# A change to a kernel

A Trainium2 kernel in Tile. Each change is traced through the code before it is run; then its result is given, and at the end why.

## The inputs

From the reference program:

~~~python
D_MODEL = 1024
BATCH = 1
SEQ = 1024
DEPTH = 1
CHUNK = 64
CONV_CH = D_MODEL // 2
CONV_WIDTH = 31
RET_HEADS = 8
RET_DV = (D_MODEL // 2) // RET_HEADS
RET_DK = RET_DV // 2
D_MIX = CONV_CH + RET_HEADS * RET_DV
N_MEM = 256
XATTN_HEADS = 4
XATTN_HEAD_DIM = D_MODEL // XATTN_HEADS
D_FF = 4 * D_MODEL
ROPE_BASE = 10000.0
EPS = 1e-6
IN_SPLITS = (CONV_CH, CONV_CH, RET_HEADS * RET_DK, RET_HEADS * RET_DK, RET_HEADS * RET_DV, RET_HEADS * RET_DV)
D_IN = sum(IN_SPLITS)
GRID_W = 64
CTX_LEN = 256
N_HEADS = 8
N_KV_HEADS = 2
HEAD_DIM = 64
GQA_GROUP = N_HEADS // N_KV_HEADS
ATT_WIDTH = N_HEADS * HEAD_DIM
KV_WIDTH = N_KV_HEADS * HEAD_DIM
CONV_WIDTH_2 = D_MODEL - ATT_WIDTH
CONV_GROUPS = 8
CONV_K = 3
WINDOW = 128
BLOCK = 128
ROPE_THETA = 10000.0
N_EXPERTS = 16
EC_CAPACITY_FACTOR = 2
D_EXPERT = 1024
IN_WIDTH = ATT_WIDTH + 2 * KV_WIDTH + 3 * CONV_WIDTH_2
_drawn_inputs = setup_inputs
def setup_inputs(seed=0):
    out = dict(first_inputs(seed))
    for name, value in second_inputs(seed + 1).items():
        if name != "x":
            out[name + "_2"] = value
    return out
def setup_inputs(seed=0):
    import zlib
    import numpy as np
    out = dict(_drawn_inputs(seed))
    spreads = {}
    factors = {'norm_mix_w': 2.868,
     'conv_b': 3.204,
     'conv_ln_w': 5.297,
     'conv_ln_b': 6.616,
     'ret_gn_w': 6.232,
     'norm_xattn_w': 8.0,
     'norm_mem_w': 8.0,
     'norm_mlp_w': 3.073,
     'ctx_2': 3.867,
     'b_ada_2': 4.615,
     'sink_2': 8.0,
     'g_ffn_2': 3.066}
    for name, (base, spread) in spreads.items():
        noise = np.random.default_rng([zlib.crc32(name.encode()), seed]).standard_normal(out[name].shape)
        drawn = base * np.exp(spread * noise) if base else spread * noise
        out[name] = __import__('jax').numpy.asarray(drawn.astype(out[name].dtype))
    for name, factor in factors.items():
        out[name] = (out[name] * factor).astype(out[name].dtype)
    return out
~~~

## The kernel

This version passes the check below. Parts that the changes do not touch are left out, as marked.

~~~python
import math
from contextlib import ExitStack
import numpy as np
import concourse.bass as bass
import concourse.tile as tile
from concourse import mybir
from concourse._compat import with_exitstack
F32 = mybir.dt.float32
F32R = mybir.dt.float32r
BF = mybir.dt.bfloat16
I32 = mybir.dt.int32
U32 = mybir.dt.uint32
AF = mybir.ActivationFunctionType
OP = mybir.AluOpType
AX = mybir.AxisListType
EPS = 1e-6
MLP_CHUNKS = [2, 2] + [4] * 7
D = 1024
S = 1024
HALF = 512
NEG = -1.0e30
INV_FREQ = [1.0, 0.5623413324356079, 0.3162277638912201, 0.17782793939113617,
            0.10000000149011612, 0.05623413249850273, 0.03162277489900589,
            0.017782794311642647, 0.009999999776482582, 0.005623413249850273,
            0.003162277629598975, 0.0017782794311642647, 0.0010000000474974513,
            0.000562341301701963, 0.0003162277571391314, 0.00017782794020604342]
@with_exitstack
def tile_kernel(ctx: ExitStack, tc: tile.TileContext, d, out, stop=None, dbg=None):
    nc = tc.nc
    pe, act, dve, pool = nc.tensor, nc.scalar, nc.vector, nc.gpsimd
    cst = ctx.enter_context(tc.tile_pool(name="cst", bufs=1))
    ty = ctx.enter_context(tc.tile_pool(name="ty", bufs=1))
    sb = ctx.enter_context(tc.tile_pool(name="sb", bufs=1))
    psum = ExitStack()
    ps = [psum.enter_context(tc.tile_pool(name="psA", bufs=1, space=bass.MemoryType.PSUM))]
    def new_psum(name):
        psum.close()
        ps[0] = psum.enter_context(tc.tile_pool(name=name, bufs=1, space=bass.MemoryType.PSUM))
    ctx.callback(psum.close)
    dr = ctx.enter_context(tc.tile_pool(name="dr", bufs=1, space=bass.MemoryType.DRAM))
    cnt = [0]
    def nm(s):
        cnt[0] += 1
        return f"{s}_{cnt[0]}"
    def R(i, shape, dt=F32, name="r"):
        return sb.tile(shape, dt, tag=f"R{i}", bufs=1, name=nm(name))
    def T(i, shape, dt=F32, name="t"):
        return sb.tile(shape, dt, tag=f"T{i}", bufs=1, name=nm(name))
    def B(i, name="b"):
        return ps[0].tile([128, 512], F32, tag=f"B{i}", bufs=1, name=nm(name))
    class Ring:
        def __init__(self, items):
            self.items, self.n = list(items), 0
        def __call__(self):
            self.n += 1
            return self.items[(self.n - 1) % len(self.items)]
    tn = {}
    ty.tile([128, 72], F32, name="pad")
    def tiny(shape, role=None, ring=32):
        n = tn.get(role, 0)
        tn[role] = n + 1
        return ty.tile(shape, F32, tag=f"y{role or ''}{n % ring}", bufs=1, name=nm("y"))
    cst.tile([128, 16], F32, name="pad")
    ident = cst.tile([128, 128], F32, name="ident")
    with tc.high_priority(offset=3900):
        nc.sync.dma_start(ident, d["ident"])
    small = cst.tile([128, 216], F32, name="small")
    with tc.high_priority(offset=3890):
        nc.sync.dma_start(small, d["small"])
    kc = cst.tile([128, 40], F32, name="kc")
# ... lines 71 to 80 left out
    invf = kc[:, 22:38]
    def bcast(t, src, n):
        nc.sync.dma_start(t, bass.AP(tensor=src.tensor, offset=src.offset, ap=[[0, 128], [1, n]]))
        return t
    def bc(i, src, n=1024):
        return bcast(R(i, [128, n], name="bc"), src, n)
    def split(hi, lo, src):
        act.activation(hi, src, AF.Copy)
        dve.tensor_sub(lo, src, hi.bitcast(F32))
    raw_ring = [Ring([("raw", i) for i in range(3)])]
    w_ring = [Ring(range(5))]
    def raw_unit(src):
        pre, i = raw_ring[0]()
        raw = sb.tile([128, 1024], F32, tag=f"{pre}{i}", bufs=1, name=nm("raw"))
        nc.sync.dma_start(raw, src)
        return raw
    def wunits(src, i0, n, ahead=1500):
        res = []
        with tc.high_priority(offset=ahead):
            for u in range(i0, i0 + n):
                raw = raw_unit(src[u])
                w = sb.tile([128, 2, 1024], F32R, tag=f"W{w_ring[0]()}", bufs=1, name=nm("w"))
                split(w[:, 0, :], w[:, 1, :], raw)
                res.append(w)
        return res
    def mm3(out_, l, r, first, last):
        pe.matmul(out_, l[0], r[0], start=first, stop=False)
        pe.matmul(out_, l[0], r[1], start=False, stop=False)
        pe.matmul(out_, l[1], r[0], start=False, stop=last)
    def tm_part(p, lhs, units, k0, first, last):
        n = 2 * len(units)
        for k in range(n):
            w = units[k // 2]
            o = (k % 2) * 512
            mm3(p, lhs(k0 + k), (w[:, 0, o:o + 512], w[:, 1, o:o + 512]), first and k == 0, last and k == n - 1)
    def tm_block(p, lhs, units):
        tm_part(p, lhs, units, 0, True, True)
    def fm_block(p, unit, rhs, n=512):
        for k in range(8):
            mm3(p[:, :n], (unit[:, 0, k * 128:(k + 1) * 128], unit[:, 1, k * 128:(k + 1) * 128]),
                rhs(k), k == 0, k == 7)
    def rsqrt_of(ss, scale, n=1, eps=EPS):
        v = tiny([128, n])
        dve.tensor_scalar(v, ss, scale, eps, op0=OP.mult, op1=OP.add)
        s = tiny([128, n])
        act.activation(s, v, AF.Sqrt)
# ... lines 127 to 130 left out
        dve.tensor_mul(a, a, v)
        dve.tensor_scalar(a, a, -0.5, 1.5, op0=OP.mult, op1=OP.add)
        r2 = tiny([128, n])
        dve.tensor_mul(r2, r, a)
        return r2
    junk = cst.tile([128, 1024], BF, name="junk")
    def sumsq(x):
        ss = tiny([128, 1])
        act.activation(junk, x, AF.Square, accum_out=ss)
        return ss
    def row_rstd(x):
        return rsqrt_of(sumsq(x), 1.0 / D)
    def unit_rows(x):
        dve.tensor_scalar(x, x, row_rstd(x), None, op0=OP.mult)
        return x
    junk2 = T(6, [128, 1024], BF, name="junk2")
    def unit_tiles(xs):
        n = len(xs)
        ss = tiny([128, n])
        for j, x in enumerate(xs):
            if j % 2 == 0:
                act.activation(junk, x, AF.Square, accum_out=ss[:, j:j + 1])
            else:
                dve.tensor_tensor_reduce(out=junk2, in0=x, in1=x, op0=OP.mult, op1=OP.add, scale=1.0, scalar=0.0,
                                         accum_out=ss[:, j:j + 1])
        r = rsqrt_of(ss, 1.0 / D, n)
        for j, x in enumerate(xs):
            if j % 2 == 0:
                dve.tensor_scalar(x, x, r[:, j:j + 1], None, op0=OP.mult)
            else:
                act.activation(x, x, AF.Copy, scale=r[:, j:j + 1])
        return xs
    def scaled(dst, x, r, gain):
        dve.scalar_tensor_tensor(dst, x, r, gain, op0=OP.mult, op1=OP.mult)
        return dst
    tmod = Ring([4, 5, 7])
    def evac_split(hi, lo, p, gain=None, shift=None):
# ... lines 168 to 170 left out
        elif shift is None:
            act.activation(hi, p, AF.Copy, scale=gain)
            dve.scalar_tensor_tensor(lo, p, gain, hi.bitcast(F32), op0=OP.mult, op1=OP.subtract)
        else:
            n = p.shape[-1]
            f = T(tmod(), [128, n], name="mod")
# ... lines 177 to 179 left out
    def col(c, k):
        return None if c is None else c[:, k:k + 1]
    def to_fm(xs, regs, banks, name="hT", gain=None, shift=None):
        res = []
        for k, reg in enumerate(regs):
            p = B(banks(), "ptT")
            for j, x in enumerate(xs):
                pe.transpose(p[:, j * 128:(j + 1) * 128], x[:, k * 128:(k + 1) * 128], ident)
            h = R(reg, [128, 2, 512], F32R, name=name)
            evac_split(h[:, 0, :], h[:, 1, :], p, col(gain, k), col(shift, k))
            res.append(h)
        return res
    def fm_pairs(xs, regs, banks, gain, shift=None):
        res = []
        for kp in range(4):
            p = B(banks(), "ptP")
            for kk in range(2):
                for j, x in enumerate(xs):
                    o = kk * 256 + j * 128
                    k = 2 * kp + kk
# ... lines 200 to 202 left out
            for kk in range(2):
                k = 2 * kp + kk
                evac_split(h[:, kk, 0, :], h[:, kk, 1, :], p3[:, kk, :], col(gain, k), col(shift, k))
            res.append(h)
        return res
    def pair_rhs(hP, sl):
        def f(k):
            h = hP[k // 2]
            return (h[:, k % 2, 0, sl], h[:, k % 2, 1, sl])
        return f
    def fm_one(x, regs, banks, parts=(0, 1), res=None, gain=None, shift=None):
        res = {} if res is None else res
        for kp in parts:
            p = B(banks(), "pt1")
# ... lines 217 to 220 left out
            if gain is None:
                evac_split(h[:, 0, :], h[:, 1, :], p)
            else:
                f = T(tmod(), [128, 512], name="mod")
                for kk in range(4):
# ... lines 226 to 230 left out
        def f(k):
            h = res[k // 4]
            o = (k % 4) * 128
            return (h[:, 0, o:o + 128], h[:, 1, o:o + 128])
        return f, res
    def tile_of(hT, t):
        half, j = divmod(t, 4)
        def f(k):
            h = hT[half][k]
            return (h[:, 0, j * 128:(j + 1) * 128], h[:, 1, j * 128:(j + 1) * 128])
        return f
    def half_of(hT, half):
        def f(k):
            h = hT[half][k]
            return (h[:, 0, :], h[:, 1, :])
        return f
    def rows(t, n=1):
        return slice(t * 128, (t + n) * 128)
    def dbg_store(name, ap, src):
        if dbg is not None and name in dbg:
            nc.gpsimd.dma_start(dbg[name][ap], src)
    def load(t, src):
        nc.sync.dma_start(t, src)
        return t
    def store(dst, t):
        nc.sync.dma_start(dst, t)
    def dram(shape, name, dt=F32):
        return dr.tile(shape, dt, name=name)
    H = {0: list(range(0, 8)), 1: list(range(8, 16))}
# ... lines 260 to 263 left out
    warm = tiny([128, 1])
    with tc.high_priority(offset=4500):
        dve.memset(warm, 1.0)
        act.activation(warm, warm, AF.Sqrt)
    for half in range(2):
        with tc.high_priority(offset=4000 if half == 0 else 0):
            xs = [load(R([17, 18, 19, 20, 24, 25, 26, 27][half * 4 + j], [128, 1024], name="x"), x_d[rows(half * 4 + j), :])
                  for j in range(4)]
# ... lines 272 to 274 left out
    pos_i = cst.tile([128, 8], I32, name="pos_i")
    load(pos_i, d["positions"])
    posf = cst.tile([128, 8], F32, name="posf")
# ... lines 278 to 282 left out
    TWO_PI = 2 * math.pi
# ... lines 284 to 286 left out
    MAGIC = 12582912.0
    def turns(k, a, unit):
        dve.tensor_scalar(k, a, 1.0 / (TWO_PI * unit), MAGIC, op0=OP.mult, op1=OP.add)
        dve.tensor_scalar(k, k, MAGIC, unit, op0=OP.subtract, op1=OP.mult)
    def less(a, k, c):
        dve.scalar_tensor_tensor(a, k, -c, a, op0=OP.mult, op1=OP.add)
    turns(k1, ang, 1024.0)
    less(ang, k1, C1)
# ... lines 295 to 299 left out
    less(ang, k2, C3)
    dve.tensor_scalar(a2_, ang, math.pi / 2, None, op0=OP.add)
    turns(k2, a2_, 1.0)
    less(a2_, k2, C1)
# ... lines 304 to 313 left out
    for c in range(4):
        ub, ua = wunits(d["w_in_fm"], 2 * c, 2)
        for half in range(2):
            sl = slice(half * HALF, (half + 1) * HALF)
            p = B(pm(), "cb")
            fm_block(p, ub, half_of(hT, half))
            sg = T(tr(), [128, 512], name="sg")
            act.activation(sg, p, AF.Sigmoid)
            p = B(pm(), "ca")
            fm_block(p, ua, half_of(hT, half))
            uh = T(tr2(), [128, 512], name="uh")
            dve.tensor_mul(uh, p, sg)
            store(u_d[c][:, sl], uh)
    with tc.high_priority(offset=-3000):
        for c in range(4):
            uc = load(R(17 + c % 2, [128, 1024], name="u"), u_d[c])
            yc = R(19 + c % 2, [128, 1024], name="y")
            dve.tensor_scalar(yc, uc, convw[:, c, 30:31], convb[:, c:c + 1], op0=OP.mult, op1=OP.add)
            for s in range(1, 31):
                dve.scalar_tensor_tensor(yc[:, s:], uc[:, :1024 - s], convw[:, c, 30 - s:31 - s], yc[:, s:],
                                         op0=OP.mult, op1=OP.add)
            store(y_d[c], yc)
    qr_d = [dram([128, 2, 512], f"qr_{t}") for t in range(8)]
    v_d = [dram([128, 512], f"v_{t}") for t in range(8)]
    yr_d = [dram([128, 512], f"yr_{t}") for t in range(8)]
    uni = wunits(d["w_in_tm"], 4, 4)
    for t in range(8):
        p = B(pm(), "qk")
        tm_block(p, tile_of(hT, t), uni)
        r2 = T(tr(), [128, 512], name="qkr")
        dst = r2.rearrange("p (g h f) -> p g h f", g=16, h=2)
        pv = p.rearrange("p (g h f) -> p (g h) f", g=16, h=2)
        A = T(4 + 2 * (t % 2), [128, 512], name="rotA")
# ... lines 347 to 351 left out
        A = A.rearrange("p (g h f) -> p g h f", g=16, h=2)
# ... lines 353 to 355 left out
        store(qr_d[t][:, 0, :], r2)
    uni = wunits(d["w_in_tm"], 8, 4)
    pv_ring = Ring([0, 1])
    uv = uni
    def v_tile(t):
        p = B(pv_ring(), "v")
        tm_block(p, tile_of(hT, t), uv)
        r2 = T(tr2(), [128, 512], name="vt")
        act.activation(r2, p, AF.Copy)
        store(v_d[t], r2)
    M = load(R(21, [128, 8, 128], name="M"), d["decay"].rearrange("p (h i) -> p h i", h=8))
# ... lines 367 to 370 left out
    def retention(t):
        if t == 0:
            dve.memset(qbd, 0.0)
            qkTs.append(R(6, [128, 2, 512], name="qkT"))
            dve.memset(kvm, 0.0)
        qr = load(R(4 + t % 2, [128, 2, 512], name="qr"), qr_d[t])
# ... lines 377 to 383 left out
        for hh in range(4):
            hs = slice(32 * hh, 32 * hh + 32)
            act.activation(qbd[hs, :, hh, :], p[hs, 0:256].rearrange("p (b i) -> p b i", b=2), AF.Copy)
        PT = []
        for b in range(2):
            p = B(3 + b, "sc")
            pe.matmul(p, qkT[:, (2 + b) * 128:(3 + b) * 128], qbd[:, b].rearrange("p h i -> p (h i)"), start=True, stop=True)
            pf = T(2 + b, [128, 512], name="pf")
            dve.tensor_mul(pf, p, M[:, 4 * b:4 * b + 4, :].rearrange("p h i -> p (h i)"))
            PT.append(pf)
        yF = T(4, [128, 4, 128], name="yF")
        for b in range(2):
            p = B(3 + b, "yin")
            for q in range(2):
                ps_ = slice(q * 256, (q + 1) * 256)
                pe.matmul(p[:, ps_], vt[:, rows(2 * b + q)], PT[b][:, ps_], start=True, stop=True)
            pv = p.rearrange("p (q h i) -> p q h i", q=2, h=2)
            for r in range(2):
# ... lines 402 to 407 left out
        if t > 0:
            px = B(5, "yx")
            for b in range(2):
                ss = slice(b * 256, (b + 1) * 256)
                pe.matmul(px[:, ss], qkT[:, rows(b)], St[:, ss], start=True, stop=True)
            yx = T(6, [128, 8, 64], name="yx")
            dve.tensor_mul(yx, px.rearrange("p (h e) -> p h e", h=8), xi[:, :, None].to_broadcast([128, 8, 64]))
            dve.tensor_add(yt, p3, yx)
        else:
            dve.tensor_copy(yt, p3)
        if t < 7:
# ... lines 419 to 423 left out
            for b in range(2):
                vs = slice(b * 256, (b + 1) * 256)
                pe.matmul(p[:, vs], kzf[:, rows(b)], vt[:, vs], start=True, stop=True)
            p4 = p.rearrange("p (b h e) -> p b h e", b=2, h=4)
            for hh in range(4):
                hs = slice(32 * hh, 32 * hh + 32)
                act.activation(kvm[hs, :, hh, :], p4[hs, :, hh, :], AF.Copy)
            if t == 0:
                dve.tensor_copy(St, kvm.rearrange("p b h e -> p (b h e)"))
            else:
                for b in range(2):
                    vs = slice(b * 256, (b + 1) * 256)
                    dve.scalar_tensor_tensor(St[:, vs], St[:, vs], g128[:, b:b + 1], kvm[:, b].rearrange("p h e -> p (h e)"),
                                             op0=OP.mult, op1=OP.add)
        st = tiny([128, 8, 6], "bst", 1)
        with tc.high_priority(offset=200):
            mv = tiny([128, 8, 2], "bmv", 2)
            for h in range(8):
# ... lines 442 to 450 left out
    for t in range(8):
        v_tile(t)
    ug = wunits(d["w_in_tm"], 0, 4)
    def rg_tile(t):
        p = B(pv_ring(), "rg")
        tm_block(p, tile_of(hT, t), ug)
        r2 = T(tr2(), [128, 512], name="rg")
        act.activation(r2, p, AF.Silu)
        store(qr_d[t][:, 1, :], r2)
# ... lines 460 to 466 left out
    H = {0: [0, 1, 2, 3, 8, 9, 10, 11], 1: [4, 5, 6, 7, 12, 13, 14, 15]}
    ptl = Ring([6, 7])
    zr = Ring([0, 1, 2, 3])
    def merged_ret(half):
        yr = [R(17 + 2 * half + i, [128, 2, 512], name="yr") for i in range(2)]
        for j in range(4):
            load(yr[j // 2][:, j % 2, :], yr_d[half * 4 + j])
        return to_fm([yr[j // 2][:, j % 2, :] for j in range(4)], H[half][:4], ptl, name="mT", gain=g_ret)
    def merged_conv(half):
        hs = slice(half * HALF, (half + 1) * HALF)
        yh = [R(17 + i, [128, 2, 512], name="yh") for i in range(2)]
        for c in range(4):
            load(yh[c // 2][:, c % 2, :], y_d[c][:, hs])
        zs = []
        for j in range(4):
# ... lines 482 to 490 left out
            dve.tensor_scalar(z, p, mv[:, 0:1], r, op0=OP.subtract, op1=OP.mult)
            zs.append(z)
        con = []
        for c in range(4):
# ... lines 495 to 499 left out
            m = R(H[half][4 + c], [128, 2, 512], F32R, name="mT")
            split(m[:, 0, :], m[:, 1, :], f)
            con.append(m)
        return con
    con = [merged_conv(half) for half in range(2)]
# ... lines 505 to 507 left out
    for h in range(4):
        uni = wunits(d["xk_fm"], 2 * h, 2)
        p = B(pmem(), "km")
        for b in range(2):
            fm_block(p[:, b * 256:(b + 1) * 256], uni[b], pair_rhs(memT, slice(0, 256)), n=256)
        kt = R(24 + h, [128, 2, 512], F32R, name="Kt")
        evac_split(kt[:, 0, :], kt[:, 1, :], p)
        Kt.append(kt)
    for nb in range(2):
        uni = wunits(d["xv_tm"], 4 * nb, 4)
        for j in range(2):
            p = B(pmem(), "vm")
            tm_block(p, pair_rhs(memT, rows(j)), uni)
            vt = R(28 + 2 * nb + j, [128, 2, 512], F32R, name="Vt")
            evac_split(vt[:, 0, :], vt[:, 1, :], p)
            Vt[j, nb] = vt
    ret.append(merged_ret(1))
    mT = {half: con[half] + ret[half] for half in range(2)}
    hxT = Ring([4, 5, 6, 7])
    def add_out(src, units_src, act_T, tiles, dst_d, name, hxr):
        for nb in range(2):
            uni = wunits(units_src, 4 * nb, 4)
            cs = slice(nb * 512, (nb + 1) * 512)
            for t in tiles:
                x = load(hxr(), src[rows(t), cs])
                p = B(pm(), "wo")
                tm_block(p, tile_of(act_T, t), uni)
                dve.tensor_add(x, p, x)
                store(dst_d[rows(t), cs], x)
                dbg_store(name, (rows(t), cs), x)
    def hx_place():
        return T(hxT(), [128, 512], name="hx")
    def normed(src, half, g, regs, hregs, name):
        xs = []
        for j in range(4):
            x = load(R(regs[j], [128, 1024], name="hin"), src[rows(half * 4 + j), :])
            xs.append(unit_rows(x))
        return to_fm(xs, hregs, pt, name=name, gain=g)
    h1_d = dram([1024, 1024], "h1_d")
    h2_d = dram([1024, 1024], "h2_d")
    HIN = [17, 18, 19, 20]
# ... lines 549 to 553 left out
    def xattn(half):
        oT = []
        for h in range(4):
            uni = wunits(d["xq_fm"], 2 * h, 2)
            qT = []
            for b in range(2):
                p = B(pm(), "q")
                fm_block(p, uni[b], half_of(hq, half))
                q = R([16, 22][b], [128, 2, 512], F32R, name="qT")
                evac_split(q[:, 0, :], q[:, 1, :], p)
                qT.append(q)
            Ps = []
            for jp in range(2):
                p = B(pt(), "sc")
                for jj in range(2):
                    js = rows(2 * jp + jj)
                    for b in range(2):
                        ks = slice(b * 256, (b + 1) * 256)
                        mm3(p[:, jj * 256:(jj + 1) * 256], (qT[b][:, 0, js], qT[b][:, 1, js]),
                            (Kt[h][:, 0, ks], Kt[h][:, 1, ks]), b == 0, b == 1)
                mx = tiny([128, 2])
# ... lines 575 to 578 left out
                P = T(Pring(), [128, 2, 256], name="P")
# ... lines 580 to 585 left out
                for jj in range(2):
                    dve.tensor_scalar(P[:, jj, :], P[:, jj, :], rs[:, jj:jj + 1], None, op0=OP.mult)
                    Ps.append(P[:, jj, :])
            PT = []
            for m in range(2):
                p = B(pt(), "PT")
                for j in range(4):
                    pe.transpose(p[:, rows(j)], Ps[j][:, rows(m)], ident)
                pr = R([21, 23][m], [128, 2, 512], F32R, name="PT")
                evac_split(pr[:, 0, :], pr[:, 1, :], p)
                PT.append(pr)
            for b in range(2):
                p = B(pm(), "o")
                nb, c0 = divmod(h * 256 + b * 128, 512)
                for m in range(2):
                    vt = Vt[m, nb]
                    mm3(p, (vt[:, 0, c0:c0 + 128], vt[:, 1, c0:c0 + 128]), (PT[m][:, 0, :], PT[m][:, 1, :]),
                        m == 0, m == 1)
                o = R(H[1][2 * h + b], [128, 2, 512], F32R, name="oT")
                evac_split(o[:, 0, :], o[:, 1, :], p)
                oT.append(o)
        return {half: oT}
    oT = xattn(0)
    hq[1] = normed(h1_d, 1, g_x, HIN, H[0], "hq")
    add_out(h1_d, d["xo_tm"], oT, range(4), h2_d, "h2", hx_place)
    oT = xattn(1)
    hm = {}
    hm[0] = normed(h2_d, 0, g_mlp, HIN, H[0], "hm")
    add_out(h1_d, d["xo_tm"], oT, range(4, 8), h2_d, "h2", hx_place)
    hm[1] = normed(h2_d, 1, g_mlp, HIN, H[1], "hm")
    acc = [load(R(24 + t, [128, 1024], name="acc"), h2_d[rows(t), :]) for t in range(8)]
    mod_d = dram([4, 1024], "mod_d")
    mws = T(8, [128, 512], name="mws")
    mjunk = mws[:, 0:256].bitcast(BF)
    mpart = mws[:, 256:384].rearrange("p (h n) -> p h n", h=2)
    crow = {}
    for o in range(2):
        for h in range(2):
            c = bcast(T(4 + 2 * o + h, [128, 512], name="crow"), d["c_rows"][o, h * 512:(h + 1) * 512], 512)
            act.activation(c, c, AF.Silu)
            crow[o, h] = c
    def mod_blocks(b0, n):
        for b in range(b0, b0 + n):
            raw = load(R(32, [128, 1024], name="wada"), d["w_ada"][b])
            for o in range(2 if b < 16 else 1):
                for h in range(2):
                    dve.tensor_tensor_reduce(out=mjunk, in0=raw[:, h * 512:(h + 1) * 512], in1=crow[o, h],
                                             op0=OP.mult, op1=OP.add, scale=1.0, scalar=0.0,
                                             accum_out=mpart[:, h, 48 * o + b:48 * o + b + 1])
    rr = Ring([0, 1])
    rv = Ring([2, 3])
    UT = {0: [16, 21, 22, 23], 1: [17, 18, 19, 20]}
    ch0 = 0
    for ch, fbs in enumerate(MLP_CHUNKS):
        uT = {0: [], 1: []}
        for fb in range(fbs):
            uni = wunits(d["up_fm"], ch0 + fb, 1)
            for half in range(2):
                p = B(pm(), "up")
                fm_block(p, uni[0], half_of(hm, half))
                r = T(rr(), [128, 512], name="relu")
                act.activation(r, p, AF.Relu)
                v = T(rv(), [128, 512], name="sq")
                act.activation(v, r, AF.Square)
                ut = R(UT[half][fb], [128, 2, 512], F32R, name="uT")
                dve.tensor_copy(ut[:, 0, :], v)
                dve.tensor_sub(ut[:, 1, :], v, ut[:, 0, :].bitcast(F32))
                uT[half].append(ut)
        nu = fbs // 2
        if ch < 8:
            order = [(nb, t) for nb in range(2) for t in range(8)]
        else:
            order = [(nb, t) for t in range(8) for nb in range(2)]
        uni = {}
        for nb, t in order:
            if nb not in uni:
                uni[nb] = wunits(d["down_tm"], ch0 + nb * nu, nu)
            sl = slice(nb * 512, (nb + 1) * 512)
            p = B(pm(), "dn")
            tm_block(p, tile_of(uT, t), uni[nb])
            dve.tensor_add(acc[t][:, sl], p, acc[t][:, sl])
        ch0 += fbs
        if 1 <= ch < 7:
            mod_blocks(8 * ch - 8, 8)
    def row_bc(i, r):
        return bc(i, mod_d[r - 2:r - 1, :])
    def gain_of(i, src, r, tmp):
        a = row_bc(i, r)
        g = bc(tmp, src)
        dve.scalar_tensor_tensor(a, a, 1.0, g, op0=OP.add, op1=OP.mult)
        return a
    wf = bc(32, d["norm_f_w"])
    modT = cst.tile([128, 64], F32, name="modT")
    bcol = load(T(5, [128, 64], name="bcol"), d["b_col"])
    dve.tensor_add(modT, mpart[:, 0, :], mpart[:, 1, :])
    dve.tensor_add(modT, modT, bcol)
    a1, ca1, a2c = (cst.tile([128, 8], F32, name=n) for n in ("a1", "ca1", "a2c"))
    for a, o, g in ((a1, 8, g_mix), (ca1, 56, g_mix), (a2c, 32, g_ffn)):
        dve.scalar_tensor_tensor(a, modT[:, o:o + 8], 1.0, g, op0=OP.add, op1=OP.mult)
    sh1, csh, sh2c = modT[:, 0:8], modT[:, 48:56], modT[:, 24:32]
    p = B(pt(), "modT")
    pe.transpose(p[:32, 0:128], modT[:, 16:48], ident)
    mrow = T(6, [32, 128], name="mrow")
    act.activation(mrow, p[:32, 0:128], AF.Copy)
    store(mod_d.rearrange("r (k p) -> (r k) p", k=8), mrow)
    x2_d = dram([1024, 1024], "x2_d")
    hT2 = {}
    Z = [4, 5, 6, 7, 16, 17, 18, 19]
    zs = []
    for t in range(8):
        x = acc[t]
        dbg_store("h3", (rows(t), slice(0, 1024)), x)
        s1 = sumsq(x)
        dve.tensor_mul(x, x, wf)
        s2 = sumsq(x)
        r = rsqrt_of(s1, 1.0 / D)
        q2 = tiny([128, 1])
        dve.tensor_mul(q2, r, r)
        dve.tensor_mul(q2, q2, s2)
        r2 = rsqrt_of(q2, 1.0 / D)
        r3 = tiny([128, 1])
        dve.tensor_mul(r3, r, r2)
        z = R(Z[t], [128, 1024], name="z")
        dve.tensor_scalar(z, x, r3, None, op0=OP.mult)
        act.activation(x, x, AF.Copy, scale=r)
        store(x2_d[rows(t), :], x)
        zs.append(z)
    cx = [unit_rows(load(R(12 + j, [128, 1024], name="ctx"), d["ctx"][rows(j), :])) for j in range(2)]
    hT2[0] = to_fm(zs[:4], H[0], pt, name="hT2", gain=a1, shift=sh1)
    rope = load(T(8, [128, 2, 8, 32], name="rope"), d["rope"].rearrange("p (c t f) -> p c t f", c=2, t=8))
    def rotate(dst, p, nh, t):
        pv = p.rearrange("p (g f) -> p g f", f=32)
        A = T(2, [128, nh * 64], name="rA")
# ... lines 719 to 723 left out
        A = A.rearrange("p (h x f) -> p h x f", h=nh, x=2)
# ... lines 725 to 728 left out
    kvn = [0]
    def kv_tile(lhs, uni, t, kdst, vdst):
        kvn[0] += 1
        p = B(pm(), "kv")
        for k in range(8):
            w = uni[k // 4]
            o = (k % 4) * 256
            mm3(p[:, :256], lhs(k), (w[:, 0, o:o + 256], w[:, 1, o:o + 256]), k == 0, k == 7)
        wk = T(kvn[0] % 2, [128, 512], F32R, name="kd")
        kr = T(6, [128, 128], name="kr")
        if t is not None:
            rotate(kr, p[:, 0:128], 2, t)
        else:
            act.activation(kr, p[:, 0:128], AF.Copy)
        kd = wk.rearrange("p (h l i e) -> p h l i e", h=2, l=2, i=2)
# ... lines 744 to 753 left out
        pv = p[:, 128:256].rearrange("p (h e) -> p h e", h=2)
        with tc.high_priority(offset=100):
            evac_split(v2[:, :, 0, :], v2[:, :, 1, :], pv)
    K2 = [R(24 + i, [128, 1024], F32R, name="K2") for i in range(4)]
    K2c = R(22, [128, 4, 256], F32R, name="K2c")
    V2 = [R(i, [128, 4, 256], F32R, name="V2") for i in (23, 20, 21)]
    q_d = [dram([128, 512], f"q_{t}") for t in range(8)]
    def kv_latent(t, uni):
        kv_tile(tile_of(hT2, t), uni, t, [K2[i][:, rows(t)] for i in range(4)], V2[1 + t // 4][:, t % 4, :])
    def q_tile(t, uni):
        p = B(pm(), "q2")
        tm_block(p, tile_of(hT2, t), uni)
        qr = T(t % 2, [128, 512], name="qr")
        rotate(qr, p, 8, t)
        store(q_d[t], qr)
    ukv = wunits(d["w_in2_kv"], 0, 2)
    for t in range(4):
        kv_latent(t, ukv)
# ... lines 772 to 774 left out
    hT2[1] = to_fm(zs[4:], H[1], pt, name="hT2", gain=a1, shift=sh1)
    uq = wunits(d["w_in2_q"], 0, 4)
    for t in range(8):
        q_tile(t, uq)
    ukv = wunits(d["w_in2_kv"], 0, 2)
    for t in range(4, 8):
        kv_latent(t, ukv)
    sink8 = cst.tile([128, 8], F32, name="sink8")
    bcast(sink8, d["sink"], 8)
    nsink = cst.tile([128, 8], F32, name="nsink")
# ... lines 785 to 791 left out
    PO = Ring([5])
    PTB = Ring([6, 7])
    pT = Ring([(0, 1), (2, 3)])
    w_ring[0] = Ring(range(4))
    PW = sb.tile([128, 3, 640], F32, tag="W4", bufs=1, name="PW")
    def p_place(kv, i):
        if kv == 0:
            return R(28 + i, [128, 640], name="P2")
        return R(18, [128, 640], name="P2") if i == 3 else PW[:, i, :]
    def attention(t):
        qt = load(T(6, [128, 512], name="qt"), q_d[t])
# ... lines 803 to 807 left out
        for r in range(2):
            src = p4[64 * r:64 * r + 64, :, :]
            act.activation(qT[0:64, :, r, :], src, AF.Copy)
            dve.tensor_sub(qT[64:128, :, r, :], src, qT[0:64, :, r, :].bitcast(F32))
        qT = qT.rearrange("p h r i -> p (h r) i")
        lo, hi = max(t - 1, 0), min(t + 1, 7)
        nl = (hi - lo + 1) * 128
        m0 = 0 if t > 0 else 128
        for kv in range(2):
            Pl = []
            for hp in range(2):
# ... lines 819 to 821 left out
                for jj in range(2):
                    h = h0 + jj
                    s2 = ps[0].tile([128, 1024], F32, tag=f"D{jj}", bufs=1, name=nm("s2"))
                    pc, pl, sc = s2[:, 256:512], s2[:, 512:512 + nl], s2[:, 256:512 + nl]
                    pe.matmul(pl, identr, wmr[:, m0:m0 + nl], start=True, stop=False)
                    for l in range(2):
                        pe.matmul(pl, qT[:, h, :], K2[2 * kv + l][:, lo * 128:lo * 128 + nl],
                                  start=False, stop=(l == 1))
                    for l in range(2):
                        pe.matmul(pc, qT[:, h, :], K2c[:, 2 * kv + l, :], start=(l == 0), stop=(l == 1))
                    mx = tiny([128, 1])
                    with tc.high_priority(offset=1000):
                        dve.tensor_reduce(mx, sc, axis=AX.X, op=OP.max)
                        dve.scalar_tensor_tensor(nmx[:, jj:jj + 1], mx, -0.125, nsink[:, h:h + 1], op0=OP.mult, op1=OP.min)
                    P = p_place(kv, 2 * hp + jj)
                    act.activation(P[:, :256 + nl], sc, AF.Exp, bias=nmx[:, jj:jj + 1], scale=0.125,
                                   accum_out=sm[:, 0, jj:jj + 1])
                    Pl.append(P)
                dve.tensor_add(sm[:, 2, :], sink8[:, h0:h0 + 2], nmx)
                act.activation(sm[:, 1, :], sm[:, 2, :], AF.Exp)
# ... lines 842 to 844 left out
                for jj in range(2):
                    P = Pl[2 * hp + jj]
# ... lines 847 to 849 left out
            for kb in range(nkb):
# ... lines 851 to 855 left out
                evac_split(ph, pl_, p)
                vt = kb if kb < 2 else 4 + lo + kb - 2
                vv = V2[vt // 4][:, vt % 4, kv * 128:(kv + 1) * 128]
                last = kb == nkb - 1
                if last:
                    pe.matmul(po[:64, :], vv[:, :64], pl_, start=False, stop=False)
                pe.matmul(po, vv, ph, start=(kb == 0), stop=last)
                if not last:
                    pe.matmul(po[:64, :], vv[:, :64], pl_, start=False, stop=False)
            cor = T(4, [128, 512], name="cor")
            act.activation(cor[64:128, :], po[64:128, :], AF.Copy)
# ... lines 867 to 874 left out
    for c in range(4):
        uni = wunits(d["w_in2_fm"], 3 * c, 3)
        uc = R(16, [128, 1024], name="u2")
        yc = R(17, [128, 1024], name="y2")
        for half in range(2):
            sl = slice(half * HALF, (half + 1) * HALF)
            g = T(8, [128, 512], name="cg")
            p = B(pmc(), "cg")
            fm_block(p, uni[0], half_of(hT2, half))
            with tc.high_priority(offset=2000):
                act.activation(g, p, AF.Copy)
            p = B(pmc(), "hv")
            fm_block(p, uni[1], half_of(hT2, half))
            with tc.high_priority(offset=2000):
                dve.tensor_mul(uc[:, sl], p, g)
        with tc.high_priority(offset=2000):
            dve.tensor_scalar(yc, uc, convw2[:, c, 1:2], None, op0=OP.mult)
            dve.scalar_tensor_tensor(yc[:, 1:], uc[:, :1023], convw2[:, c, 0:1], yc[:, 1:], op0=OP.mult, op1=OP.add)
            dve.scalar_tensor_tensor(yc[:, :1023], uc[:, 1:], convw2[:, c, 2:3], yc[:, :1023], op0=OP.mult, op1=OP.add)
        c_d[c] = dram([128, 1024], f"c_{c}")
        for half in range(2):
            sl = slice(half * HALF, (half + 1) * HALF)
            p = B(pmc(), "bg")
            fm_block(p, uni[2], half_of(hT2, half))
            with tc.high_priority(offset=2000):
                dve.tensor_mul(yc[:, sl], p, yc[:, sl])
            store(c_d[c][:, sl], yc[:, sl])
    w_ring[0] = Ring(range(5))
    new_psum("psC")
    gt1 = row_bc(16, 2)
# ... lines 905 to 915 left out
    lbias = cst.tile([128, 16], F32, name="lbias")
# ... lines 917 to 940 left out
    def mixed(half):
        m2 = []
        for kp in range(4):
            f = R(mfr(), [128, 2, 512], name="mf")
            for i in range(2):
                k = 2 * kp + i
                load(f[:, i, :], at_d[half][rows(k), :] if k < 4 else c_d[k - 4][:, half * 512:(half + 1) * 512])
            for i in range(2):
                m = R(H[half][2 * kp + i], [128, 2, 512], F32R, name="m2")
                split(m[:, 0, :], m[:, 1, :], f[:, i, :])
                m2.append(m)
        m2 = {half: m2}
        hx = [load(R(24 + 4 * half + j, [128, 1024], name="x2"), x2_d[rows(half * 4 + j), :]) for j in range(4)]
        af = aff[:, :, 32 * half:32 * half + 16]
        for nb in range(2):
            uni = wunits(d["w_out2_tm"], 4 * nb, 4)
            for j in range(4):
                t = half * 4 + j
                x = hx[j]
                p = B(pw(), "wo2")
                tm_block(p, tile_of(m2, t), uni)
                sl = slice(nb * 512, (nb + 1) * 512)
                g = T(gtr(), [128, 512], name="gated")
                dve.tensor_mul(g, p, gt1[:, sl])
                dve.tensor_add(x[:, sl], g, x[:, sl])
                if nb == 0:
                    continue
# ... lines 968 to 976 left out
                if t < 7:
                    r = row_rstd(x)
                else:
                    ss = tiny([128, 1])
                    dve.tensor_tensor_reduce(out=junk3, in0=x, in1=x, op0=OP.mult, op1=OP.add, scale=1.0,
                                             scalar=0.0, accum_out=ss)
                    r = rsqrt_of(ss, 1.0 / D)
                store(x3_d[rows(t), :], x)
                dbg_store("x3", (rows(t), slice(0, 1024)), x)
                dve.scalar_tensor_tensor(af[:, j, :], pl[:, :16], r, lbias, op0=OP.mult, op1=OP.add)
                if t >= 6:
                    late.append((t, x, r))
                    continue
                scaled(x, x, r, a2)
# ... lines 991 to 996 left out
        sm = tiny([128, 4])
        dve.tensor_reduce(sm, af, axis=AX.X, op=OP.add)
        dve.reciprocal(sm, sm)
        dve.tensor_mul(af, af, sm[:, :, None].to_broadcast([128, 4, 16]))
# ... lines 1001 to 1007 left out
    G, Iu, If = top[:, 0, :], top[:, 1, :].bitcast(U32), top[:, 2, :]
    Gr = top[:, 3, :]
    dve.memset(top[:, 2:4, :], 0.0)
    src = p[:48, :]
    for r in range(16):
        sl = slice(8 * r, 8 * r + 8)
        dve.max(G[:, sl], src)
        dve.max_index(Iu[:, sl], G[:, sl], src)
        if r < 15:
            dve.match_replace(out=aT, in_to_replace=G[:, sl], in_values=src, imm_value=-1.0)
            src = aT
    for a in late:
        late_rows(*a)
    act.activation(Gr[0:16, :], G[0:16, :], AF.Copy)
    act.activation(Gr[32:48, :], G[32:48, ::-1], AF.Copy)
    dve.tensor_copy(If[0:16, :], Iu[0:16, :])
    dve.tensor_scalar(If[32:48, :], Iu[32:48, ::-1], 512.0, None, op0=OP.add)
    gi = T(0, [128, 6, 16], name="gi")
    p = B(4, "GT")
# ... lines 1027 to 1030 left out
    GT = cst.tile([128, 16], F32, name="GT")
    IT = cst.tile([128, 16], U32, name="IT")
# ... lines 1033 to 1040 left out
    PTB = Ring([6, 7])
# ... lines 1042 to 1045 left out
    def gather(e):
        xs = R(28, [128, 1024], name="xs")
        nc.gpsimd.indirect_dma_start(out=xs, out_offset=None, in_=hf_d,
                                     in_offset=bass.IndirectOffsetOnAxis(ap=IT[:, e:e + 1], axis=0))
        xT[e] = fm_one(xs, [29, 30], PTB)[0]
    gather(0)
    for e in range(16):
# ... lines 1053 to 1055 left out
        for nb in range(2):
            sl = slice(nb * 512, (nb + 1) * 512)
            if e + nb:
                ua = wunits(d["experts"], e * 24 + nb * 8, 4)
            else:
                with tc.issue_after(it_ins.ins):
                    ua = wunits(d["experts"], 0, 4)
# ... lines 1063 to 1080 left out
        for nb in range(2):
# ... lines 1082 to 1087 left out
    sq = tiny([128, 1])
# ... lines 1089 to 1094 left out
    for t4 in (0, 4):
# ... lines 1096 to 1102 left out
    with tc.high_priority(offset=1500):
        ss = tiny([128, 2])
        for nb in range(2):
# ... lines 1106 to 1113 left out
def _tm(W, cols):
    K = W.shape[0]
    res = []
    for c0 in cols:
        b = W[:, c0:c0 + 512].reshape(K // 256, 2, 128, 512)
        res.append(np.transpose(b, (0, 2, 1, 3)).reshape(K // 256, 128, 1024))
    return np.ascontiguousarray(np.concatenate(res, 0))
def _fm(W, cols):
    res = []
    for c0 in cols:
        b = W[:, c0:c0 + 128].reshape(-1, 8, 128, 128)
        res.append(np.transpose(b, (0, 2, 1, 3)).reshape(-1, 128, 1024))
    return np.ascontiguousarray(np.concatenate(res, 0))
def _colp(v):
    return np.ascontiguousarray(v.reshape(-1, 128).T)
def _constants():
# ... lines 1130 to 1144 left out
    same = (j // 64) == (i // 64)
    M = np.zeros((128, 8, 128), np.float64)
# ... lines 1147 to 1149 left out
    col = np.tile(np.arange(64), 16).astype(np.float32)
# ... lines 1151 to 1160 left out
def layout(inputs):
# ... lines 1162 to 1185 left out
    W = f["w_in"]
# ... lines 1187 to 1195 left out
    chunks, r0 = [], 0
    for fbs in MLP_CHUNKS:
# ... lines 1198 to 1201 left out
    W = f["w_in_2"][0]
# ... lines 1203 to 1211 left out
        for nb in (0, 512):
# ... lines 1213 to 1217 left out
def build(shapes, stop=None, dbg=None):
    import concourse.bacc as bacc
    nc = bacc.Bacc("TRN2", target_bir_lowering=False, num_devices=1)
    d = {n: nc.dram_tensor(n, s, dt, kind="ExternalInput").ap() for n, (s, dt) in shapes.items()}
    out = nc.dram_tensor("out_0_dram", (S, D), F32, kind="ExternalOutput").ap()
    dd = {n: nc.dram_tensor(n, s, F32, kind="ExternalOutput").ap() for n, s in (dbg or {}).items()}
    with tile.TileContext(nc) as tc:
        tile_kernel(tc, d, out, stop=stop, dbg=dd)
    return nc
def kernel(**inputs):
    from concourse.bass_utils import run_bass_kernel_spmd as _run
    arrays = layout(inputs)
    nc = build({n: (v.shape, mybir.dt.from_np(v.dtype)) for n, v in arrays.items()})
    r = _run(nc, [arrays], core_ids=[0])
    return r.results[0]["out_0_dram"].reshape(1, S, D)
~~~

## The check

Each version is built for the chip and then run in the instruction-level simulator with its race detector on. The run must end, and the outputs must be finite and agree with the reference within bounds. A version can fail by a data race, a semaphore race, a deadlock, NaN or inf, wrong values, a read of memory that it has not written, or a refusal by the build. The simulator fills memory that was never written with NaN and refuses most reads of bytes that still belong to an earlier tile. Tile gives a tile its slot at its first write; tiles of one tag take their slots in the order in which the code first writes them, while other ready work may be reordered; a deadlock over slots is found when the kernel is built.

## Change 1, to the kernel above

~~~diff
--- before.py
+++ after.py
@@ -15,6 +15,7 @@
 AX = mybir.AxisListType
 EPS = 1e-6
 MLP_CHUNKS = [2, 2] + [4] * 7
+MOD_BLOCKS = [8, 8] + [5] * 6 + [2]
 D = 1024
 S = 1024
 HALF = 512
@@ -635,8 +636,7 @@
     rr = Ring([0, 1])
     rv = Ring([2, 3])
     UT = {0: [16, 21, 22, 23], 1: [17, 18, 19, 20]}
-    ch0 = 0
-    for ch, fbs in enumerate(MLP_CHUNKS):
+    def mlp_chunk(ch, ch0, fbs, last):
         uT = {0: [], 1: []}
         for fb in range(fbs):
             uni = wunits(d["up_fm"], ch0 + fb, 1)
@@ -652,7 +652,7 @@
                 dve.tensor_sub(ut[:, 1, :], v, ut[:, 0, :].bitcast(F32))
                 uT[half].append(ut)
         nu = fbs // 2
-        if ch < 8:
+        if not last:
             order = [(nb, t) for nb in range(2) for t in range(8)]
         else:
             order = [(nb, t) for t in range(8) for nb in range(2)]
@@ -664,9 +664,113 @@
             p = B(pm(), "dn")
             tm_block(p, tile_of(uT, t), uni[nb])
             dve.tensor_add(acc[t][:, sl], p, acc[t][:, sl])
+    pu = Ring([4, 5, 6, 7])
+    def x_place(i, name):
+        if i < 4:
+            return [R(16 + 2 * i + f, [128, 2, 512], F32R, name=name) for f in range(2)]
+        w = sb.tile([128, 2, 2, 512], F32R, tag=f"W{i - 1}", bufs=1, name=nm(name))
+        return [w[:, 0], w[:, 1]]
+    def mlp_chunk_7(ch0):
+        def u_block(unit, half, place):
+            p = B(pu(), "up")
+            fm_block(p, unit, half_of(hm, half))
+            v = T(place, [128, 512], name="sq")
+            act.activation(v, p, AF.Relu)
+            act.activation(v, v, AF.Square)
+            return v
+        def put(op, v):
+            split(op[:, 0, :], op[:, 1, :], v)
+        def w_place():
+            return sb.tile([128, 2, 1024], F32R, tag=f"W{w_ring[0]()}", bufs=1, name=nm("w"))
+        def product(bank, op, w, first):
+            for j in range(4):
+                for f in range(2):
+                    o = f * 512
+                    l0, l1 = op[f][:, 0, rows(j)], op[f][:, 1, rows(j)]
+                    r0, r1 = w[:, 0, o:o + 512], w[:, 1, o:o + 512]
+                    for i, (l, r) in enumerate(((l0, r0), (l0, r1), (l1, r0))):
+                        pe.matmul(bank[j], l, r, start=first and f + i == 0, stop=f == 1 and i == 2,
+                                  skip_group_check=not first)
+        def add(bank, half, nb):
+            sl = slice(nb * 512, (nb + 1) * 512)
+            for j in range(4):
+                a = acc[4 * half + j]
+                dve.tensor_add(a[:, sl], bank[j], a[:, sl])
+        xA, xB = x_place(0, "x11"), x_place(1, "s3")
+        s3, x21 = [], []
+        for f in range(2):
+            uni = wunits(d["up_fm"], ch0 + f, 1)
+            a = u_block(uni[0], 0, 2 * f)
+            put(xA[f], a)
+            b = u_block(uni[0], 1, 2 * f + 1)
+            dve.tensor_sub(a, a, b)
+            put(xB[f], a)
+            s3.append(a)
+            x21.append(b)
+        w = wunits(d["down_tm"], ch0, 1)[0]
+        bA = [B(j, "dnA") for j in range(4)]
+        product(bA, xA, w, True)
+        add(bA, 0, 0)
+        xC, xD, xE, xF, xG = (x_place(i, n) for i, n in ((2, "x22"), (3, "s1"), (4, "s2"), (5, "x12"), (0, "s4")))
+        for f in range(2):
+            uni = wunits(d["up_fm"], ch0 + 2 + f, 1)
+            b = u_block(uni[0], 1, 6)
+            put(xC[f], b)
+            dve.tensor_add(x21[f], x21[f], b)
+            put(xD[f], x21[f])
+            dve.tensor_sub(s3[f], b, s3[f])
+            put(xE[f], s3[f])
+            a = u_block(uni[0], 0, 7)
+            put(xF[f], a)
+            dve.tensor_sub(a, a, s3[f])
+            put(xG[f], a)
+        def wsplit(src):
+            w = w_place()
+            split(w[:, 0, :], w[:, 1, :], src)
+            return w
+        with tc.high_priority(offset=1500):
+            y12, y22, y11 = (raw_unit(d["down_tm"][ch0 + i]) for i in (2, 3, 0))
+            dve.tensor_sub(y11, y12, y11)
+            t1 = wsplit(y11)
+            dve.tensor_sub(y11, y22, y11)
+            t2 = wsplit(y11)
+            dve.tensor_sub(y12, y22, y12)
+            t3 = wsplit(y12)
+        bB = [B(4 + j, "dnB") for j in range(4)]
+        product(bB, xD, t1, True)
+        add(bB, 1, 1)
+        product(bA, xE, t2, False)
+        add(bA, 0, 1)
+        with tc.high_priority(offset=1500):
+            y21 = raw_unit(d["down_tm"][ch0 + 1])
+            dve.tensor_sub(y11, y21, y11)
+            t4 = wsplit(y11)
+            w22 = wsplit(y22)
+            w21 = wsplit(y21)
+        product(bA, xB, t3, False)
+        add(bA, 1, 1)
+        product(bA, xC, t4, False)
+        add(bA, 1, 0)
+        product(bB, xG, w22, False)
+        add(bB, 0, 1)
+        bC = [B(j, "dnC") for j in range(4)]
+        product(bC, xF, w21, True)
+        add(bC, 0, 0)
+    ch0 = 0
+    mb = 0
+    for ch, fbs in enumerate(MLP_CHUNKS):
+        if ch == 2:
+            w_ring[0] = Ring(range(3))
+        if ch == len(MLP_CHUNKS) - 1:
+            w_ring[0] = Ring(range(5))
+        if 2 <= ch < len(MLP_CHUNKS) - 1:
+            mlp_chunk_7(ch0)
+        else:
+            mlp_chunk(ch, ch0, fbs, ch == len(MLP_CHUNKS) - 1)
         ch0 += fbs
-        if 1 <= ch < 7:
-            mod_blocks(8 * ch - 8, 8)
+        n = MOD_BLOCKS[ch]
+        mod_blocks(mb, n)
+        mb += n
     def row_bc(i, r):
         return bc(i, mod_d[r - 2:r - 1, :])
     def gain_of(i, src, r, tmp):
~~~

### Trace

1. Hunks in order.
   - `MOD_BLOCKS = [8, 8] + [5] * 6 + [2]` is a new list of nine counts.
   - The loop body becomes `mlp_chunk(ch, ch0, fbs, last)`, with `if ch < 8` replaced by `if not last`.
   - `pu`, `x_place` and `mlp_chunk_7` are new. They touch tags R16 to R23, W0 to W4, T0 to T3, T6, T7, the raw ring and banks B0 to B7.
   - The driver switches `w_ring[0]` to three slots at ch 2 and back to five at ch 8, and calls `mod_blocks(mb, n)` after every chunk.

2. Counts. `MLP_CHUNKS` has 9 entries and `MOD_BLOCKS` has 2+6+1 = 9. The sum is 16+30+2 = 48, equal to the old six calls of 8. `mb` takes 0, 8, 16, 21, ..., 41, 46 and ends at 48. `mpart` columns 0..47 (o=0) and 48..63 (o=1, b<16) are all written before `dve.tensor_add(modT, ...)`. `ch0` takes 0, 2, 4, 8, ..., 28 as before.

3. T6 and T7. `crow[o, h]` lives in `T(4 + 2 * o + h)`, so crow[1,0] is T6 and crow[1,1] is T7, while `u_block(uni[0], 1, 6)` and `u_block(uni[0], 0, 7)` take those tags. Is crow[1,*] read after ch 2 writes them? `for o in range(2 if b < 16 else 1)` reads o=1 only for b<16. Chunks 0 and 1 do b = 0..15, before the first `mlp_chunk_7`. With the old schedule, b = 8..15 came at ch 2; the new list removes that. T4, T5 and T8 (`mws`) are not taken by the new code.

4. Which blocks are the units? The old code read `ch0 + nb * nu + k//2` with nu=2. So unit 0 is Y11, 1 is Y21 (second 256 rows, columns 0..511), 2 is Y12 and 3 is Y22. `(2, 3, 0)` gives y12, y22, y11, and `ch0 + 1` gives y21. Each holds [128, 2*512], and `o = f * 512` picks block f, as `tm_part` does.

5. Algebra on the left side.
   - First loop: a = x11 and b = x21. `dve.tensor_sub(a, a, b)` gives S3 = x11-x21, after `put(xA[f], a)` has read a.
   - Second loop: b = x22. x21 becomes S1 = x21+x22. `tensor_sub(s3[f], b, s3[f])` gives x22-x11+x21 = S2.
   - a = x12, and a-S2 = S4.

6. Algebra on the right. y11 becomes T1 = y12-y11, then T2 = y22-T1. y12 becomes T3 = y22-y12. Later y11 becomes y21-T2, the negative of the usual T4. Each overwrite follows the split that read the old value, and Tile tracks that write after read.

7. Sums.
   - bA = P1 = x11·y11, added to (half 0, nb 0).
   - bB = S1·T1 = P5, added to (1,1).
   - bA += S2·T2 (P6), added to (0,1); bA += S3·T3 (P7), added to (1,1); bA += x22·(y21-T2), added to (1,0).
   - bB += S4·y22, added to (0,1).
   - bC = x12·y21, added to (0,0).
   
   Hence C11 = P1+P2, C12 = P1+P6+P5+P3, C22 = P5+P1+P6+P7 and C21 = P1+P6+P7-P4. This is Winograd's form, and each is right. Check of C21 by expansion of the x22 terms: S2·T2 gives x22·T2, and x22·(y21-T2) leaves x22·y21, as wanted.

8. PSUM. Each `bank[j]` is a whole bank [128,512]. In the first product `start=first and f + i == 0` is true once per bank; f=1 and the later products have start=False. Could another group clear bA's bits between products? bA holds B0..B3; `pu` and bB use only B4..B7, and `mod_blocks` uses no bank. Nothing starts in B0..B3 before bC, which is coded after bA's last `add`. As the Trainium skill's PSUM page states, a matmul without the first flag adds where the bit is set, and a synchronised read of a partial sum is allowed; VectorE reads do not change the bits. bB's `product(bB, xG, w22, False)` is likewise alone in its banks. VectorE's read of bank j and TensorE's next write there are ordered by Tile's tracking.

9. Does the reopened group meet a group check? `skip_group_check=not first` is passed exactly for products that reopen a stopped group. The printed lines do not show that keyword's definition; no fault follows from that.

10. Banks of `pu`: four u_blocks use B4, B5, B6, B7 and four more the same; then bB takes B4..B7 after the evacuating Relu has read them. Next chunk, B4's u_block waits for `add(bB, 0, 1)`, earlier in code.

11. W ring, chunk 2: u0 W0, u1 W1, d W2, u2 W0, u3 W1, t1 W2, t2 W0, t3 W1, t4 W2, w22 W0, w21 W1. Does any allocation need a release that comes later in code? t1 needs d, read by `product(bA, xA, ...)`; t4 needs t1, read by the bB product; w22 needs t2, read with xE; w21 needs t3, read with xB. Each reader is coded before the use. High priority raises t4, w22 and w21, but each slot's predecessor is coded and read earlier. Eleven uses leave the phase shifted by 2, while the distance stays three. S2 and x12 sit in W3 and W4, outside the three-slot ring; ch 8 returns to five slots after their reads.

12. Raw ring, three slots: u0 r0, u1 r1, d r2, u2 r0, u3 r1, y12 r2, y22 r0, y11 r1, y21 r2. y21 replaces y12, whose last read is the t3 split, already coded. The next chunk's u0 replaces y22 (last read w22), u1 replaces y11 (last read t4), and down replaces y21 (last read w21). Left-out lines might alter the ring; with more slots the distances only grow.

13. R tags. x_place(0..3) uses R16..R23. xG reuses R16/17 after `product(bA, xA, w, True)`, whose inputs do not depend on xG. xB in R18/19 lives until the T3 product, and nobody else takes it. hm is R0..R15, acc R24..R31, and the ada raw is R32. Chunk 1's uT in R16, R17, R18 and R21 was read by its down matmuls. The first R32 use moves to after ch 0; `mlp_chunk` does not touch R32.

14. T0..T3: a0 T0, b0 T1, a1 T2, b1 T3. S3/S2 stay in T0/T2, and x21/S1 in T1/T3, until the second loop ends. T6 and T7 for f=1 follow the reads for f=0.

15. Shapes and space. `w[:, 0]` of [128,2,2,512] is [128,2,512]; the W tile is 2048 words = 8 KiB, equal to [128,2,1024]. The T and R uses are 2 and 4 KiB, in tags already that large. Operands start at partition 0, and no GpSimd op touches PSUM.

16. Precision. S2 and T2 sum three blocks, so rounding grows a few times. The hi/lo split follows fp32 differences, and accumulation is fp32. Could a later expert choice (`dve.max` over scores) flip? Only where two scores nearly tie; the error stays near fp32 level, so this is possible but unlikely.

17. Weighing. No certain fault was found. The riskiest new accesses are T6/T7 over crow, closed by `range(2 if b < 16 else 1)` with `[8, 8]` first, and the resumed bA banks, closed by `pu = Ring([4, 5, 6, 7])`. What remains is rounding against the bounds and the unseen keyword. The forecast is a pass.

Verdict before the run: it passes the check (chance of passing: 82 in 100).

### Result

The version passed the check. It also gave the right result on a Trainium2 chip.

## Why change 1 passed

A near version deadlocked:

~~~text
DeadlockException: Deadlock detected!
Tile ctx_1770_10943 (needed by I-10944, InstDMACopy from kernel.py::254) is waiting for a slot of tag 'R12' of pool 'sb' (bufs=1); all of that tag's slots are held by hm_1074_6057.
Tile ctx_1777_10960 (needed by I-10961, InstDMACopy from kernel.py::254) is waiting for a slot of tag 'R13' of pool 'sb' (bufs=1); all of that tag's slots are held by hm_1076_6065.
Tile raw_1242_7169 (needed by I-7170, InstDMACopy from kernel.py::96) is waiting for a slot of tag 'raw2' of pool 'sb' (bufs=1); all of that tag's slots are held by raw_1232_7091.
[cut]
~~~

From that version to this one (the hunks that bear on the fault; 4 others are left out):

~~~diff
--- before.py
+++ after.py
@@ -727,5 +730,5 @@
             return w
         with tc.high_priority(offset=1500):
-            y11, y12, y22 = (raw_unit(d["down_tm"][ch0 + i]) for i in (0, 2, 3))
+            y12, y22, y11 = (raw_unit(d["down_tm"][ch0 + i]) for i in (2, 3, 0))
             dve.tensor_sub(y11, y12, y11)
             t1 = wsplit(y11)
~~~

The tightest place is the three-slot raw ring, `Ring([("raw", i) for i in range(3)])`. One `mlp_chunk_7` calls `raw_unit` nine times: u0, u1, down, u2, u3, then three down blocks, then `y21`. The ninth call takes the tag of the sixth, whatever the starting phase.

The near version unpacked `y11, y12, y22` in that order, so `y11` was sixth. `y21` then needed y11's slot, while `dve.tensor_sub(y11, y21, y11)` has to read both. The load waits for y11's release, and that release waits for the load. The message's first raw entry, raw_1242 waiting on 'raw2' held by raw_1232, fits this pair: between `y11` and `y21` the code takes nine names (`y12`, `y22`, `t1`, `t2`, `t3` and the four `dnB` banks), so their numbers differ by ten. With the ring at phase 0 on entry, as the trace counts, `y11` and `y21` both land on raw2. The entries for R12 and R13, held by hm tiles, are likely downstream, since hm is still needed by later chunks.

The passing line `y12, y22, y11 = (... for i in (2, 3, 0))` puts `y12` sixth. Its last reads, `dve.tensor_sub(y12, y22, y12)` and `t3 = wsplit(y12)`, need nothing from `y21`, so the slot frees. The deciding rule, that a tag's slot is reused only after every reader of its holder, rests on the code's `bufs=1` tags and the message.

The trace in hindsight. Step 12 decided it: `y21` takes the slot of `y12`, whose last read is the t3 split. That is the line the near version lacked.

Step 11 is false in "Each reader is coded before the use" and "each slot's predecessor is coded and read earlier". The last W use, `w21 = wsplit(y21)`, takes W1 from t3, and `product(bA, xB, t3, False)` is coded after it. It is safe because that product needs neither `w21` nor `y21`, so t3 is released.

Step 6 is too broad in "Each overwrite follows the split that read the old value": the loaded `y11` and `y12` are never split, and their last reads are the in-place subtractions that overwrite them. The values are right all the same.

Step 9 rested on the unprinted keyword and step 16 on a guess about rounding. The result settles both for this build and these inputs. Step 12 also assumed that left-out lines keep three raw slots.

To carry over. When a rewritten loop keeps loaded tiles alive across later loads from a small ring of single-slot tags, count the calls and name the holder each new load displaces; no remaining read of that holder may depend on the new load. A reader coded later is harmless only if it does not depend on the new tile.
